# A change to a kernel

A Trainium2 kernel in Tile for eight cores. Each change is traced through the code before it is run; then its result is given, and at the end why.

## The inputs

From the reference program:

~~~python
D_MODEL = 1024
BATCH = 1
SEQ = 512
DEPTH = 1
D_MIX = D_MODEL
D_HGRN = D_MIX // 2
HGRN_HEAD_DIM = 128
HGRN_HEADS = D_HGRN // HGRN_HEAD_DIM
HGRN_CHUNK = 64
D_ATTN = D_MIX - D_HGRN
ATTN_HEAD_DIM = 64
ATTN_HEADS = D_ATTN // ATTN_HEAD_DIM
DILATED_PATTERNS = ((128, 1), (512, 4), (2048, 16))
D_IN_PROJ = 4 * D_HGRN + 3 * D_ATTN
N_EXPERTS = 32
TOP_K = 4
D_EXPERT = D_MODEL
SWIGLU_ALPHA = 1.702
SWIGLU_LIMIT = 7.0
MOE_BLOCK = 128
NORM_EPS = 1e-6
kernel_name = 'hymba_hgrn2_dilated_moe_block'
_drawn_inputs = setup_float32
def setup_float32(seed: int = 0) -> dict:
    key = jax.random.key(0)
    ks = jax.random.split(key, 16)
    f32 = jnp.float32
    nrm = lambda k, shape, scale: jax.random.normal(k, shape, f32) * scale
    return {
        'x': jax.random.normal(ks[0], (BATCH, SEQ, D_MODEL), f32),
        'norm1_g': 1.0 + nrm(ks[1], (DEPTH, D_MODEL), 0.02),
        'w_in': nrm(ks[2], (DEPTH, D_MODEL, D_IN_PROJ), D_MODEL ** -0.5),
        'hgrn_lb_logits': nrm(ks[3], (DEPTH + 1, D_HGRN), 0.5),
        'hgrn_norm_g': 1.0 + nrm(ks[4], (DEPTH, D_HGRN), 0.02),
        'attn_norm_g': 1.0 + nrm(ks[5], (DEPTH, D_ATTN), 0.02),
        'w_out': nrm(ks[6], (DEPTH, D_MIX, D_MODEL), D_MIX ** -0.5),
        'norm2_g': 1.0 + nrm(ks[7], (DEPTH, D_MODEL), 0.02),
        'router_w': nrm(ks[8], (DEPTH, D_MODEL, N_EXPERTS), D_MODEL ** -0.5),
        'router_b': nrm(ks[9], (DEPTH, N_EXPERTS), 0.01),
        'w_up': nrm(ks[10], (DEPTH, N_EXPERTS, D_MODEL, 2 * D_EXPERT), D_MODEL ** -0.5),
        'b_up': nrm(ks[11], (DEPTH, N_EXPERTS, 2 * D_EXPERT), 0.01),
        'w_down': nrm(ks[12], (DEPTH, N_EXPERTS, D_EXPERT, D_MODEL), D_EXPERT ** -0.5),
        'b_down': nrm(ks[13], (DEPTH, N_EXPERTS, D_MODEL), 0.01),
        'final_norm_g': 1.0 + nrm(ks[14], (D_MODEL,), 0.02),
    }
def setup_float32(seed=0):
    import zlib
    import numpy as np
    out = dict(_drawn_inputs(seed))
    spreads = {}
    factors = {'hgrn_norm_g': 3.163, 'b_up': 8.0, 'b_down': 8.0, 'final_norm_g': 2.872}
    for name, (base, spread) in spreads.items():
        noise = np.random.default_rng([zlib.crc32(name.encode()), seed]).standard_normal(out[name].shape)
        drawn = base * np.exp(spread * noise) if base else spread * noise
        out[name] = __import__('jax').numpy.asarray(drawn.astype(out[name].dtype))
    for name, factor in factors.items():
        out[name] = (out[name] * factor).astype(out[name].dtype)
    return out
def setup_inputs():
    return {k: jnp.asarray(v).astype(jnp.bfloat16) for k, v in setup_float32(0).items()}
~~~

## The kernel

This version passes the check below.

~~~python
import numpy as np
import ml_dtypes
import concourse.bass as bass
import concourse.tile as tile
from concourse import mybir
F32 = mybir.dt.float32
BF16 = mybir.dt.bfloat16
F16 = mybir.dt.float16
U8 = mybir.dt.uint8
ALU = mybir.AluOpType
ACTF = mybir.ActivationFunctionType
AX = mybir.AxisListType
NP_BF16 = ml_dtypes.bfloat16
EPS = 1e-6
LOG_FLOOR = float(np.exp(-10.0))
P = 128
GROUPS = [list(range(8))]
def input_shard_spec():
    s8 = ("core_a", "core_b", "hbm")
    return {
        "w_up": (None, s8, None, None),
        "b_up": (None, s8, None),
        "w_down": (None, s8, None, None),
    }
def _consts():
    q = np.arange(P)[:, None]
    k = np.arange(P)[None, :]
    def logc(off):
        d = q - k + off
        c = ((d >= 0) & (d <= 128)).astype(np.float64)
        c += (d >= 0) & (d % 4 == 0)
        c += (d >= 0) & (d % 16 == 0)
        return np.where(c > 0, 8.0 * np.log(np.maximum(c, 1e-9)), -1e9)
    far, prev, diag = logc(256), logc(128), logc(0)
    amask = np.concatenate([far, far, prev, diag], axis=1).astype(np.float32)
    causal = (q <= k).astype(np.uint8)
    causal4 = np.tile(causal, (1, 4))
    ustrict = (q < k).astype(NP_BF16)
    ones = np.ones((P, P), NP_BF16)
    iota1 = np.tile(np.arange(1, P + 1)[None, :], (P, 1)).astype(NP_BF16)
    sel = np.zeros((P, 4, 64), NP_BF16)
    for p in range(P):
        for t in range(4):
            sel[p, t, t * 16 + p % 16] = 1
    ident = np.eye(P).astype(NP_BF16)
    cb = np.concatenate([ident, ustrict, ones, iota1, sel.reshape(P, 256)], axis=1)
    identf = np.eye(P).astype(np.float32)
    cf = np.concatenate([amask, identf], axis=1)
    return cb, cf, causal4
def kernel(tc, ins, outs):
    nc = tc.nc
    out = outs[0]
    V, S, G, T, SP = nc.vector, nc.scalar, nc.gpsimd, nc.tensor, nc.sync
    cb_np, cf_np, cu_np = _consts()
    cb_d = nc.inline_tensor(cb_np, name="cb")
    cf_d = nc.inline_tensor(cf_np, name="cf")
    cu_d = nc.inline_tensor(cu_np, name="cu")
    x_d = ins["x"][0]
    w_in_d = ins["w_in"][0]
    pid = nc.partition_id()
    import contextlib
    with contextlib.ExitStack() as es, nc.allow_non_contiguous_dma("small strided loads"), nc.allow_low_precision("16-bit pipeline"):
        wpool = es.enter_context(tc.sbuf_pool(name="wexp", bufs=2))
        cpool = es.enter_context(tc.sbuf_pool(name="const", bufs=1))
        ppool = es.enter_context(tc.psum_pool(name="psum", bufs=1))
        wox = contextlib.ExitStack()
        wopool = wox.enter_context(tc.sbuf_pool(name="wo", bufs=1, side="right"))
        mix = contextlib.ExitStack()
        def ps(tag, shape, dt=F32, bufs=2):
            return ppool.tile(shape, dt, name=tag, tag=tag, bufs=bufs)
        S.preload_act_table_set("natural_log_exp_and_others")
        cb = cpool.tile([P, 768], BF16, name="cbt")
        ident = cb[:, 0:128]
        ustrict = cb[:, 128:256]
        ones = cb[:, 256:384]
        iota1 = cb[:, 384:512]
        sel = cb[:, 512:768].rearrange("p (t c) -> p t c", t=4)
        identf = cpool.tile([P, P], F32, name="identf")
        identh = cpool.tile([P, P], F16, name="identh")
        xres = cpool.tile([64, 1024], BF16, name="xres")
        gcat = cpool.tile([P, 8], BF16, name="gcat")
        g2 = cpool.tile([P, 8], BF16, name="g2")
        gcatf = cpool.tile([P, 8], F32, name="gcatf")
        g2f = cpool.tile([P, 8], F32, name="g2f")
        rw = cpool.tile([P, 8, 32], BF16, name="rw")
        rwf = cpool.tile([P, 8, 32], F32, name="rwf")
        rbb = cpool.tile([64, 32], BF16, name="rbb")
        bdn = cpool.tile([32, 1024], BF16, name="bdn")
        bur = cpool.tile([32, 256], BF16, name="bur")
        bu = cpool.tile([P, 2, 32], F32, name="bu")
        x1 = cpool.tile([64, 1024], F32, name="x1")
        eps = cpool.tile([P, 1], F32, name="eps")
        mhalf = cpool.tile([P, 1], F32, name="mhalf")
        V.memset(eps[:], EPS)
        G.memset(mhalf[:], -0.5)
        def rsqrt_act(o, i, tmp):
            S.activation(tmp, i, ACTF.Ln, bias=eps[0 : i.shape[0], :])
            S.activation(o, tmp, ACTF.Exp, scale=-0.5)
        def rsqrt(o, i):
            G.tensor_scalar(o, i, EPS, None, ALU.add)
            G.tensor_tensor(o, o, mhalf[0 : o.shape[0], :], ALU.pow)
        mpool = mix.enter_context(tc.sbuf_pool(name="mix", bufs=1))
        xt = mpool.tile([P, 4, 1024], BF16, name="xt")
        w_in = mpool.tile([P, 8, 576], BF16, name="w_in")
        w_inh = w_in[:].bitcast(F16)
        cf = mpool.tile([P, 512], F32, name="cft")
        cu = mpool.tile([P, 512], U8, name="cut")
        g1 = mpool.tile([P, 8], BF16, name="g1")
        lbl = mpool.tile([P, 2], BF16, name="lbl")
        w_out = wopool.tile([P, 8, 1024], BF16, name="w_out")
        S.dma_start(out=cb[:, 0:128], in_=cb_d[:, 0:128])
        S.dma_start(out=g1[:], in_=ins["norm1_g"][0].rearrange("(k p) -> p k", p=P))
        for c in range(4):
            SP.dma_start(out=xt[:, c, :], in_=x_d[c * 128 : (c + 1) * 128, :])
        head = pid // 2
        offs = [(512 + head * 128, 0, 128), (head * 128, 128, 128), (2048 + pid * 64, 256, 64), (2560 + pid * 64, 320, 64),
                (1024 + pid * 64, 384, 64), (3072 + pid * 64, 448, 64), (1536 + pid * 64, 512, 64)]
        w_in_v = w_in_d.rearrange("(k p) c -> p k c", p=P)
        for off, o, n in offs:
            SP.dma_start(out=w_in[:, :, o : o + n], in_=w_in_v[:, :, bass.ds(off, n)])
        G.dma_start(out=lbl[:], in_=ins["hgrn_lb_logits"][:, :].rearrange("l c -> c l")[bass.ds(head * 128, 128), :])
        G.dma_start(out=cf[:], in_=cf_d[:, 0:512])
        G.dma_start(out=cu[:], in_=cu_d[:, :])
        G.dma_start(out=cb[:, 128:768], in_=cb_d[:, 128:768])
        wov = ins["w_out"][0].rearrange("(k p) c -> p k c", p=P)
        for k in range(0, 8, 4):
            SP.dma_start(out=w_out[:, k : k + 4, :], in_=wov[:, k : k + 4, :])
        SP.dma_start(out=gcat[:, 0:4], in_=ins["hgrn_norm_g"][0].rearrange("(k p) -> p k", p=P))
        SP.dma_start(out=gcat[:, 4:8], in_=ins["attn_norm_g"][0].rearrange("(k p) -> p k", p=P))
        SP.dma_start(out=g2[:], in_=ins["norm2_g"][0].rearrange("(k p) -> p k", p=P))
        SP.dma_start(out=rw[:], in_=ins["router_w"][0].rearrange("(k p) c -> p k c", p=P))
        SP.dma_start(out=rbb[:], in_=ins["router_b"][:, :].broadcast_to([64, 32]))
        SP.dma_start(out=bdn[:], in_=ins["b_down"][0])
        SP.dma_start(out=bur[:], in_=ins["b_up"][0].rearrange("e (m c) -> (e m) c", m=8))
        x_own = x_d.rearrange("(t s j) d -> t s j d", t=4, s=8)
        for t in range(4):
            SP.dma_start(out=xres[t * 16 : (t + 1) * 16, :], in_=x_own[t, bass.ds(pid, 1), :, :].rearrange("s j d -> (s j) d"))
        wu, wd, wq, gates = [], [], [], []
        def alloc_expert(pu, pd_):
            wu.append(pu.tile([P, 8, 2048], BF16, name="wu", tag="wu"))
            wd.append(pd_.tile([P, 8, 1024], BF16, name="wd", tag="wd"))
        alloc_expert(wpool, wpool)
        alloc_expert(wpool, wpool)
        sync_dep = mybir.DependencyInfo(mybir.DependencyClass.Sync, mybir.DependencyReason.DATA)
        def wdma(o, i):
            one = SP.dma_start(out=o, in_=i)
            if len(wq) >= 4:
                tc.add_manual_dep(one.ins, wq[-4].ins.name, sync_dep, reason="weight stream depth")
            for n, after in gates:
                if len(wq) == n:
                    tc.add_manual_dep(one.ins, after.ins.name, sync_dep, reason="exchange first")
            wq.append(one)
        def load_up(e):
            uv = ins["w_up"][0, e].rearrange("(k p) c -> p k c", p=P)
            for k in range(8):
                wdma(wu[e][:, k, :], uv[:, k, :])
        def load_down(e):
            dv = ins["w_down"][0, e].rearrange("(k p) c -> p k c", p=P)
            for k in range(0, 8, 2):
                wdma(wd[e][:, k : k + 2, :], dv[:, k : k + 2, :])
        def load_expert(e):
            load_up(e)
            load_down(e)
        ssq = mpool.tile([P, 4], F32, name="ssq")
        r1 = mpool.tile([P, 4], F32, name="r1")
        lnt = mpool.tile([P, 4], F32, name="lnt")
        junk = mpool.tile([P, 1024], BF16, name="junk")
        g1f = mpool.tile([P, 8], F32, name="g1f")
        onesf = mpool.tile([P, P], F32, name="onesf")
        xT = mpool.tile([P, 8, 512], BF16, name="xT")
        V.memset(onesf[:], 1.0)
        V.tensor_copy(identf[:], ident)
        V.tensor_copy(identh[:], ident)
        V.tensor_copy(g1f[:], g1[:])
        for c in range(4):
            S.activation(junk[:], xt[:, c, :], ACTF.Square, scale=1.0 / 32, accum_out=ssq[:, c : c + 1])
            pt = ps("tp", [P, 1024], BF16)
            for k in range(8):
                T.transpose(pt[:, k * 128 : (k + 1) * 128], xt[:, c, k * 128 : (k + 1) * 128], ident)
            V.tensor_copy(xT[:, :, c * 128 : (c + 1) * 128], pt[:].rearrange("p (k t) -> p k t", k=8))
        rsqrt_act(r1[:], ssq[:], lnt[:])
        prb = ps("y", [P, 512])
        for c in range(4):
            dg = mpool.tile([P, P], F32, name="dg", tag="dg", bufs=2)
            V.tensor_scalar(dg[:], identf[:], r1[:, c : c + 1], None, ALU.mult)
            T.matmul(prb[:, c * 128 : (c + 1) * 128], onesf[:], dg[:], start=True, stop=True)
        rB = mpool.tile([P, 512], F32, name="rB")
        S.copy(rB[:], prb[:])
        def scale_w(eng, o, n):
            eng.tensor_tensor(w_inh[:, :, o : o + n], w_in[:, :, o : o + n], g1f[:].unsqueeze(2).broadcast_to([P, 8, n]), ALU.mult)
        G.tensor_tensor(w_inh[:, 0:4, 0:128], w_in[:, 0:4, 0:128], g1f[:, 0:4].unsqueeze(2).broadcast_to([P, 4, 128]), ALU.mult)
        V.tensor_tensor(w_inh[:, 4:8, 0:128], w_in[:, 4:8, 0:128], g1f[:, 4:8].unsqueeze(2).broadcast_to([P, 4, 128]), ALU.mult)
        scale_w(G, 128, 128)
        scale_w(G, 256, 128)
        scale_w(G, 384, 192)
        def proj(o):
            p_ = ps("mm", [P, 512], bufs=4)
            for k in range(8):
                T.matmul(p_[:], w_inh[:, k, o : o + 128], xT[:, k, :], start=k == 0, stop=k == 7)
            return p_
        lb = mpool.tile([P, 4], F32, name="lb")
        G.tensor_tensor(lb[:, 3:4], lbl[:, 1:2], lbl[:, 0:1], ALU.subtract)
        S.activation(lb[:, 3:4], lb[:, 3:4], ACTF.Exp)
        V.tensor_scalar(lb[:, 3:4], lb[:, 3:4], 1.0, None, ALU.add)
        V.reciprocal(lb[:, 0:1], lb[:, 3:4])
        V.tensor_scalar(lb[:, 1:2], lb[:, 0:1], -1.0, 1.0, ALU.mult, ALU.add)
        V.tensor_scalar(lb[:, 2:3], lb[:, 0:1], -1.0, None, ALU.add)
        lbf = mpool.tile([P, 1], F32, name="lbf")
        V.tensor_scalar(lbf[:], lb[:, 0:1], LOG_FLOOR, None, ALU.max)
        pf = proj(0)
        sig = mpool.tile([P, 512], F32, name="sig")
        lf = mpool.tile([P, 512], F32, name="lf")
        bb = mpool.tile([P, 512], F32, name="bb")
        V.tensor_tensor(sig[:], pf[:], rB[:], ALU.mult)
        S.activation(sig[:], sig[:], ACTF.Exp, scale=-1.0)
        S.activation(sig[:], sig[:], ACTF.Ln, bias=onesf[:, 0:1])
        S.activation(sig[:], sig[:], ACTF.Exp, scale=-1.0)
        S.activation(lf[:], sig[:], ACTF.Ln, scale=lb[:, 1:2], bias=lbf[:])
        V.tensor_tensor_scan(bb[:], onesf[:, 0:1].broadcast_to([P, 512]), lf[:], 0.0, ALU.mult, ALU.add)
        ksb = mpool.tile([P, 512], F16, name="ksb")
        G.tensor_scalar(ksb[:], sig[:], lb[:, 2:3], lb[:, 1:2], ALU.mult, ALU.add)
        pq = proj(128)
        qsb = mpool.tile([P, 512], F16, name="qsb")
        V.tensor_tensor(qsb[:], pq[:], rB[:], ALU.mult)
        pa = proj(256)
        aq = mpool.tile([64, 512], F16, name="aq")
        ak = mpool.tile([64, 512], F16, name="ak")
        V.tensor_tensor(aq[:], pa[0:64, :], rB[0:64, :], ALU.mult)
        V.tensor_tensor(ak[:], pa[64:128, :], rB[64:128, :], ALU.mult)
        vav = mpool.tile([P, 4, 128], F16, name="vav")
        gr = mpool.tile([P, 4, 64], F32, name="gr")
        sg = mpool.tile([P, 4, 64], F32, name="sg")
        for c2 in range(2):
            p_ = ps("mm", [P, 2, 256], bufs=4)
            for c in range(2):
                for k in range(8):
                    t0 = (c2 * 2 + c) * 128
                    T.matmul(p_[:, c, 0:192], xT[:, k, t0 : t0 + 128], w_inh[:, k, 384:576], start=k == 0, stop=k == 7)
            rb2 = r1[:, c2 * 2 : c2 * 2 + 2].unsqueeze(2)
            V.tensor_tensor(vav[:, c2 * 2 : c2 * 2 + 2, :], p_[:, :, 0:128], rb2.broadcast_to([P, 2, 128]), ALU.mult)
            V.tensor_tensor(gr[:, c2 * 2 : c2 * 2 + 2, :], p_[:, :, 128:192], rb2.broadcast_to([P, 2, 64]), ALU.mult)
        S.activation(sg[:], gr[:], ACTF.Exp, scale=-1.0)
        S.activation(sg[:], sg[:], ACTF.Ln, bias=onesf[:, 0:1])
        S.activation(sg[:], sg[:], ACTF.Exp, scale=-1.0)
        G.tensor_tensor(sg[:], sg[:], gr[:], ALU.mult)
        mx = mpool.tile([P, 4], F32, name="mx")
        rs = mpool.tile([P, 4], F32, name="rs")
        pao = ps("y", [P, 512])
        def attend(i):
            n = (i + 1) * 128
            pS = ps("mm", [P, 512], bufs=4)
            T.matmul(pS[:, 0:n], aq[:, i * 128 : (i + 1) * 128], ak[:, 0:n], start=True, stop=True)
            sb_ = mpool.tile([P, 512], F32, name="sS", tag="sS", bufs=2)
            V.tensor_tensor_reduce(sb_[:, 0:n], pS[:, 0:n], cf[:, 512 - n : 512], -0.125, 1e30, ALU.add, ALU.min, mx[:, i : i + 1])
            pb = mpool.tile([P, 512], F16, name="pb", tag="pb", bufs=2)
            S.activation(pb[:, 0:n], sb_[:, 0:n], ACTF.Exp, scale=-1.0, bias=mx[:, i : i + 1], accum_out=rs[:, i : i + 1])
            pt = ps("tp", [P, 512], F16)
            for j in range(i + 1):
                T.transpose(pt[:, j * 128 : (j + 1) * 128], pb[:, j * 128 : (j + 1) * 128], identh[:])
            pbT = mpool.tile([P, 512], F16, name="pbT", tag="pbT", bufs=2)
            V.tensor_copy(pbT[:, 0:n], pt[:, 0:n])
            for j in range(i + 1):
                T.matmul(pao[:, i * 64 : (i + 1) * 64], pbT[:, j * 128 : (j + 1) * 128], vav[:, j, 64:128], start=j == 0, stop=j == i)
        lv = {}
        for B in (256, 128, 64, 32, 16):
            n = 512 // (2 * B)
            dd = mpool.tile([P, 512], F32, name="dd", tag="dd", bufs=2)
            pp = mpool.tile([P, 512], F16, name=f"pp{B}")
            v4 = lambda t: t[:].rearrange("p (n h b) -> p n h b", n=n, h=2)
            bv, dv, pv_, qv, kv = v4(bb), v4(dd), v4(pp), v4(qsb), v4(ksb)
            cc = bv[:, :, 0, B - 1 : B].broadcast_to([P, n, B])
            V.tensor_tensor(dv[:, :, 0, :], cc, bv[:, :, 0, :], ALU.subtract)
            V.tensor_tensor(dv[:, :, 1, :], bv[:, :, 1, :], cc, ALU.subtract)
            S.activation(pp[:], dd[:], ACTF.Exp)
            V.tensor_tensor(pv_[:, :, 0, :], kv[:, :, 0, :], pv_[:, :, 0, :], ALU.mult)
            V.tensor_tensor(pv_[:, :, 1, :], qv[:, :, 1, :], pv_[:, :, 1, :], ALU.mult)
            lv[B] = pp
            if B in (128, 64, 32, 16):
                attend({128: 0, 64: 1, 32: 2, 16: 3}[B])
        dd = mpool.tile([P, 512], F32, name="dd", tag="dd", bufs=2)
        bv = bb[:].rearrange("p (n b) -> p n b", n=32)
        V.tensor_tensor(dd[:].rearrange("p (n b) -> p n b", n=32), bv, bv[:, :, 7:8].broadcast_to([P, 32, 16]), ALU.subtract)
        eq = mpool.tile([P, 512], F32, name="eq")
        ek = mpool.tile([P, 512], F32, name="ek")
        S.activation(eq[:], dd[:], ACTF.Exp)
        S.activation(ek[:], dd[:], ACTF.Exp, scale=-1.0)
        G.tensor_tensor(eq[:], eq[:], qsb[:], ALU.mult)
        V.tensor_tensor(ek[:], ek[:], ksb[:], ALU.mult)
        pd = ps("mm", [P, 512], bufs=4)
        po1 = ps("mm", [P, 512], bufs=4)
        po2 = ps("mm", [P, 512], bufs=4)
        for c in range(2):
            T.matmul(po1[:, c * 256 : (c + 1) * 256], lv[256][:, c * 128 : (c + 1) * 128], lv[256][:, 256:512], start=True, stop=True)
        T.matmul(po2[:, 0:128], lv[128][:, 0:128], lv[128][:, 128:256], start=True, stop=True)
        T.matmul(po2[:, 128:256], lv[128][:, 256:384], lv[128][:, 384:512], start=True, stop=True)
        for c in range(4):
            T.matmul(pd[:, c * 128 : (c + 1) * 128], ek[:, c * 128 : (c + 1) * 128], eq[:, c * 128 : (c + 1) * 128], start=True, stop=True)
        for B in (64, 32, 16):
            for g in range(512 // (2 * B)):
                s0 = g * 2 * B
                c, r = s0 // 128, s0 % 128
                T.matmul(pd[r : r + B, s0 + B : s0 + 2 * B], lv[B][:, s0 : s0 + B], lv[B][:, s0 + B : s0 + 2 * B], start=True, stop=True)
        Ad = mpool.tile([P, 512], F16, name="Ad")
        A1 = mpool.tile([P, 512], F16, name="A1")
        A2 = mpool.tile([P, 256], F16, name="A2")
        G.memset(Ad[:], 0.0)
        V.copy_predicated(Ad[:], cu[:], pd[:])
        S.copy(A1[:], po1[:])
        S.copy(A2[:], po2[:, 0:256])
        pay = mpool.tile([P, 4, 132], F16, name="pay")
        payb = pay[:, :, 128:132].bitcast(BF16)
        rss = mpool.tile([P, 4], F32, name="rss")
        G.memset(pay[:, :, 130:132], 0.0)
        pho = ps("y", [P, 512])
        blk = {
            (0, 0): Ad[:, 0:128], (1, 1): Ad[:, 128:256], (2, 2): Ad[:, 256:384], (3, 3): Ad[:, 384:512],
            (0, 1): A2[:, 0:128], (2, 3): A2[:, 128:256],
            (0, 2): A1[:, 0:128], (0, 3): A1[:, 128:256], (1, 2): A1[:, 256:384], (1, 3): A1[:, 384:512],
        }
        for i in range(4):
            for s in range(i + 1):
                T.matmul(pho[:, i * 64 : (i + 1) * 64], blk[(s, i)], vav[:, s, 0:64], start=s == 0, stop=s == i)
        for i in range(4):
            S.activation(junk[:, 0:64], pho[:, i * 64 : (i + 1) * 64], ACTF.Square, scale=128.0**-0.5, accum_out=rss[:, i : i + 1])
        V.tensor_tensor(pay[:, :, 0:64], pho[:, 0:256].rearrange("p (c v) -> p c v", c=4), sg[:], ALU.mult)
        V.tensor_copy(payb[:, :, 0], rss[:])
        V.tensor_tensor(payb[:, :, 1], rss[:], payb[:, :, 0], ALU.subtract)
        V.reciprocal(rs[:], rs[:])
        rs8 = mpool.tile([P, 4], F32, name="rs8")
        V.tensor_scalar(rs8[:], rs[:], 0.125, None, ALU.mult)
        sa = mpool.tile([P, 4], F32, name="sa")
        for i in range(4):
            S.activation(junk[:, 0:64], pao[:, i * 64 : (i + 1) * 64], ACTF.Square, scale=rs8[:, i : i + 1], accum_out=sa[:, i : i + 1])
        rsqrt_act(sa[:], sa[:], lnt[:])
        V.tensor_tensor(sa[:], sa[:], rs[:], ALU.mult)
        pay_done = V.tensor_tensor(pay[:, :, 64:128], pao[:, 0:256].rearrange("p (c v) -> p c v", c=4), sa[:].unsqueeze(2).broadcast_to([P, 4, 64]), ALU.mult)
        orx = cpool.tile([64, 8, 132], F16, name="orx")
        with tc.collective(replica_groups=GROUPS, shared_outs=[orx[:]], sems=1) as cc_:
            (rv,) = cc_.sems
            inc = cc_.remote_dma_broadcast_einops(orx[:], pay[:], remote_sem=rv, rearrange="R (S j) t c -> S (t j) R c")
            cc_.wait_inc(rv, inc, acquire=[orx[:]])
        gates.append((5, pay_done))
        mix.close()
        epool = es.enter_context(tc.sbuf_pool(name="moe", bufs=1, reuse_waits="tile"))
        wu.append(epool.tile([P, 8, 2048], BF16, name="wu2"))
        mpool = epool
        V.tensor_copy(gcatf[:], gcat[:])
        V.tensor_copy(g2f[:], g2[:])
        G.tensor_tensor(rwf[:], rw[:], g2f[:].unsqueeze(2).broadcast_to([P, 8, 32]), ALU.mult)
        rh = cpool.tile([64, 4], F32, name="rh")
        rl = cpool.tile([64, 4], F32, name="rl")
        orb = orx[:, :, 128:132].bitcast(BF16)
        V.tensor_reduce(rh[:], orb[:, :, 0:2].rearrange("p (h t) o -> p h t o", t=2), AX.XY, ALU.add)
        rsqrt_act(rh[:], rh[:], rl[:])
        on = epool.tile([64, 512], F16, name="on")
        for h in range(4):
            V.tensor_scalar(on[:, h * 128 : (h + 1) * 128].rearrange("p (t v) -> p t v", t=2), orx[:, 2 * h : 2 * h + 2, 0:64], rh[:, h : h + 1], None, ALU.mult)
        onT = epool.tile([P, 8, 64], F16, name="onT")
        oa = epool.tile([64, 512], F16, name="oa")
        V.tensor_copy(oa[:].rearrange("p (r v) -> p r v", r=8), orx[:, :, 64:128])
        for hf, src in ((1, oa), (0, on)):
            pt = ps("tp", [P, 512], F16)
            for k in range(4):
                T.transpose(pt[:, k * 64 : (k + 1) * 64], src[:, k * 128 : (k + 1) * 128], identh[0:64, 0:64])
            V.tensor_tensor(onT[:, hf * 4 : hf * 4 + 4, :], pt[:, 0:256].rearrange("p (k t) -> p k t", k=4), gcatf[:, hf * 4 : hf * 4 + 4].unsqueeze(2).broadcast_to([P, 4, 64]), ALU.mult)
        s2 = cpool.tile([64, 4], F32, name="s2")
        junk = mpool.tile([64, 512], BF16, name="junk2")
        h2T = mpool.tile([P, 8, 64], F32, name="h2T")
        pr = ps("y", [P, 512])
        for hf in range(2):
            py = ps("mm", [P, 512], bufs=4)
            for i, k in enumerate((4, 5, 6, 7, 0, 1, 2, 3)):
                T.matmul(py[0:64, :], onT[:, k, :], w_out[:, k, hf * 512 : (hf + 1) * 512], start=i == 0, stop=i == 7)
            V.tensor_tensor(x1[:, hf * 512 : (hf + 1) * 512], py[0:64, :], xres[:, hf * 512 : (hf + 1) * 512], ALU.add)
            S.activation(junk[:], x1[:, hf * 512 : (hf + 1) * 512], ACTF.Square, scale=1.0 / 32, accum_out=s2[:, hf : hf + 1])
        V.tensor_tensor(s2[:, 2:3], s2[:, 0:1], s2[:, 1:2], ALU.add)
        rsqrt_act(s2[:, 2:3], s2[:, 2:3], s2[:, 3:4])
        h2p = epool.tile([64, 1024], F16, name="h2p")
        V.tensor_scalar(h2p[:, 0:512], x1[:, 0:512], s2[:, 2:3], None, ALU.mult)
        S.activation(h2p[:, 512:1024], x1[:, 512:1024], ACTF.Copy, scale=s2[:, 2:3])
        hall = epool.tile([P, 4, 1024], F16, name="hall")
        gall = epool.tile([P, 4, 32], F16, name="gall")
        with tc.collective(replica_groups=GROUPS, shared_outs=[hall[:], gall[:]], sems=2) as cc_:
            rv, rg = cc_.sems
            spread = "R (t j) d -> S (R j) t d"
            inc = cc_.remote_dma_broadcast_einops(hall[:], h2p[:], remote_sem=rv, repeat=spread, sizes={"t": 4})
            for k in range(8):
                T.transpose(pr[:, k * 64 : (k + 1) * 64], x1[:, k * 128 : (k + 1) * 128], identf[0:64, 0:64])
            V.tensor_copy(h2T[:].rearrange("p k t -> p (k t)"), pr[:])
            pl = ps("y", [P, 512])
            for k in range(8):
                T.matmul(pl[0:64, 0:32], h2T[:, k, :], rwf[:, k, :], start=k == 0, stop=k == 7)
            lg = epool.tile([64, 32], F32, name="lg")
            V.scalar_tensor_tensor(lg[:], pl[0:64, 0:32], s2[:, 2:3], rbb[:], ALU.mult, ALU.add)
            t8 = cpool.tile([64, 8], F32, name="t8")
            V.max(t8[:], lg[:])
            nm = cpool.tile([64, 4], F32, name="nm")
            V.tensor_scalar(nm[:, 0:1], t8[:, 0:1], -1.0, None, ALU.mult)
            ex = epool.tile([64, 32], F32, name="ex")
            last_exp = S.activation(ex[:], lg[:], ACTF.Exp, bias=nm[:, 0:1])
            gt = epool.tile([64, 32], F32, name="gt")
            V.scalar_tensor_tensor(gt[:], lg[:], t8[:, 3:4], ex[:], ALU.is_ge, ALU.mult, accum_out=nm[:, 1:2])
            V.reciprocal(nm[:, 2:3], nm[:, 1:2])
            gth = cpool.tile([64, 32], F16, name="gth")
            gates_done = V.tensor_scalar(gth[:], gt[:], nm[:, 2:3], None, ALU.mult)
            ing = cc_.remote_dma_broadcast_einops(gall[:], gth[:], remote_sem=rg, repeat=spread, sizes={"t": 4})
            cc_.wait_inc(rg, ing, acquire=[gall[:]])
            cc_.wait_inc(rv, inc, acquire=[hall[:]])
        wox.close()
        rpool = es.enter_context(tc.sbuf_pool(name="wd2", bufs=1, side="right", reuse_waits="tile"))
        wd.append(rpool.tile([P, 8, 1024], BF16, name="wd2"))
        gates.append((11, gates_done))
        load_expert(0)
        load_expert(1)
        load_expert(2)
        alloc_expert(wpool, wpool)
        tc.keep_in_program_order(S.preload_act_table_set("sigmoid_and_others"))
        gbT = mpool.tile([32, 64], F16, name="gbT")
        pt = ps("tp", [P, 512], F16)
        T.transpose(pt[0:32, 0:64], gth[:], identh[0:64, 0:64])
        V.tensor_copy(gbT[:], pt[0:32, 0:64])
        for hf in range(2):
            py = ps("mm", [P, 512], bufs=4)
            T.matmul(py[0:64, :], gbT[:], bdn[:, hf * 512 : (hf + 1) * 512], start=True, stop=True)
            V.tensor_tensor(x1[:, hf * 512 : (hf + 1) * 512], py[0:64, :], x1[:, hf * 512 : (hf + 1) * 512], ALU.add)
        pt = ps("tp", [P, 512], BF16)
        for pr_ in range(2):
            T.transpose(pt[:, pr_ * 32 : pr_ * 32 + 32], bur[:].rearrange("p (j t) -> p t j", t=2)[:, pr_, :], ident[0:32, 0:32])
        V.tensor_copy(bu[:], pt[:, 0:64].rearrange("p (t m) -> p t m", t=2))
        big = wpool.tile([P, 8, 2048], BF16, name="big", tag="wu")
        def bigv(i):
            return big[:, 2 * i : 2 * i + 2, :].rearrange("p a (b c) -> p (a b) c", b=2)
        fgb = epool.tile([64, 1024], BF16, name="fgb")
        SP.dma_start(out=fgb[:], in_=ins["final_norm_g"][:].unsqueeze(0).broadcast_to([64, 1024]))
        gsp = epool.tile([P, 4, 4], F16, name="gsp")
        V.tensor_copy(gsp[:], gall[:, :, bass.ds(pid * 4, 4)])
        mk = epool.tile([P, 4, 4], BF16, name="mk")
        mp = epool.tile([P, 4, 4], BF16, name="mp")
        V.tensor_scalar(mk[:], gsp[:], 0.0, None, ALU.is_gt)
        V.memset(mp[:, 0, :], 0.0)
        for c in range(1, 4):
            V.tensor_tensor(mp[:, c, :], mp[:, c - 1, :], mk[:, c - 1, :], ALU.add)
        pp_ = ps("y", [P, 512])
        T.matmul(pp_[:, 0:16], ustrict, mk[:].rearrange("p c e -> p (c e)"), start=True, stop=False)
        T.matmul(pp_[:, 0:16], ones, mp[:].rearrange("p c e -> p (c e)"), start=False, stop=True)
        pos = epool.tile([P, 4, 4], F32, name="pos")
        V.scalar_tensor_tensor(pos[:].rearrange("p c e -> p (c e)"), pp_[:, 0:16], 1.0, mk[:].rearrange("p c e -> p (c e)"), ALU.add, ALU.mult)
        Ss = epool.tile([P, 4, 4, 128], BF16, name="Ss", tag="Ss")
        for e in range(4):
            for c in range(4):
                V.tensor_scalar(Ss[:, c, e, :], iota1, pos[:, c, e : e + 1], None, ALU.is_equal)
        XT = epool.tile([P, 4, 8, 128], F16, name="XT")
        def gather(e):
            for kh in range(2):
                pg = ps("mm", [P, 512], bufs=4)
                for k in range(4):
                    for c in range(4):
                        k0 = (kh * 4 + k) * 128
                        T.matmul(pg[:, k * 128 : (k + 1) * 128], hall[:, c, k0 : k0 + 128], Ss[:, c, e, :], start=c == 0, stop=c == 3)
                V.tensor_tensor(XT[:, e, kh * 4 : kh * 4 + 4, :], pg[:].rearrange("p (k s) -> p k s", k=4), g2f[:, kh * 4 : kh * 4 + 4].unsqueeze(2).broadcast_to([P, 4, 128]), ALU.mult)
        gather(0)
        pgs = ps("y", [P, 512])
        gs = epool.tile([P, 4], F32, name="gs")
        STt = epool.tile([P, 4, 512], BF16, name="STt")
        for e in range(4):
            for c in range(4):
                T.matmul(pgs[:, e : e + 1], Ss[:, c, e, :], gsp[:, c, e : e + 1], start=c == 0, stop=c == 3)
            pt = ps("tp", [P, 512], BF16)
            for c in range(4):
                T.transpose(pt[:, c * 128 : (c + 1) * 128], Ss[:, c, e, :], ident)
            S.copy(STt[:, e, :], pt[:])
        V.tensor_copy(gs[:], pgs[:, 0:4])
        Ysb = bigv(3)
        for e in range(4):
            if e == 1:
                load_expert(3)
            uv = wu[e][:].rearrange("p k (m j t) -> p k m t j", m=8, t=2)
            hid = epool.tile([P, 8, 128], BF16, name="hid", tag="hid", bufs=2)
            for mg in range(2):
                pgl = ps("mm", [P, 512], bufs=4)
                pli = ps("mm", [P, 512], bufs=4)
                for t_, pt_ in ((0, pgl), (1, pli)):
                    for m in range(4):
                        for k in range(8):
                            T.matmul(pt_[:, m * 128 : (m + 1) * 128], uv[:, k, mg * 4 + m, t_, :], XT[:, e, k, :], start=k == 0, stop=k == 7)
                gg = epool.tile([P, 4, 128], BF16, name="gg", tag="gg", bufs=2)
                ll = epool.tile([P, 4, 128], BF16, name="ll", tag="ll", bufs=2)
                sgm = epool.tile([P, 4, 128], BF16, name="sgm", tag="sgm", bufs=2)
                for m in range(4):
                    col = e * 8 + mg * 4 + m
                    V.tensor_scalar(gg[:, m, :], pgl[:, m * 128 : (m + 1) * 128], bu[:, 0, col : col + 1], 7.0, ALU.add, ALU.min)
                    V.tensor_scalar(ll[:, m, :], pli[:, m * 128 : (m + 1) * 128], bu[:, 1, col : col + 1], 7.0, ALU.add, ALU.min)
                S.activation(sgm[:], gg[:], ACTF.Sigmoid, scale=1.702)
                V.tensor_scalar(ll[:], ll[:], -7.0, 1.0, ALU.max, ALU.add)
                V.tensor_tensor(gg[:], gg[:], ll[:], ALU.mult)
                V.tensor_tensor(hid[:, mg * 4 : (mg + 1) * 4, :], gg[:], sgm[:], ALU.mult)
            if e < 3:
                gather(e + 1)
            for hf in range(2):
                py = ps("y", [P, 512])
                for m in range(8):
                    T.matmul(py[:], hid[:, m, :], wd[e][:, m, hf * 512 : (hf + 1) * 512], start=m == 0, stop=m == 7)
                S.activation(Ysb[:, e, hf * 512 : (hf + 1) * 512], py[:], ACTF.Copy, scale=gs[:, e : e + 1])
        ysb = bigv(2)
        for c in range(4):
            for hf in range(2):
                py = ps("mm", [P, 512], bufs=4)
                for e in range(4):
                    T.matmul(py[:], STt[:, e, c * 128 : (c + 1) * 128], Ysb[:, e, hf * 512 : (hf + 1) * 512], start=e == 0, stop=e == 3)
                if hf == 0:
                    V.tensor_copy(ysb[:, c, 0:512], py[:])
                else:
                    S.copy(ysb[:, c, 512:1024], py[:])
        yrx = bigv(0)
        with tc.collective(replica_groups=GROUPS, shared_outs=[yrx], sems=1) as cc_:
            (rv,) = cc_.sems
            inc = cc_.remote_dma_broadcast_einops(yrx, ysb, remote_sem=rv, rearrange="R (S j) t d -> S (R j) t d")
            cc_.wait_inc(rv, inc, acquire=[yrx])
        x2 = epool.tile([64, 1024], F32, name="x2", tag="Ss")
        s3 = epool.tile([64, 4], F32, name="s3")
        jk = epool.tile([64, 512], BF16, name="jk")
        for hf in range(2):
            py = ps("mm", [P, 512], bufs=4)
            for t in range(4):
                T.matmul(py[0:64, :], sel[:, t, :], yrx[:, t, hf * 512 : (hf + 1) * 512], start=t == 0, stop=t == 3)
            V.tensor_tensor(x2[:, hf * 512 : (hf + 1) * 512], py[0:64, :], x1[:, hf * 512 : (hf + 1) * 512], ALU.add)
            S.activation(jk[:], x2[:, hf * 512 : (hf + 1) * 512], ACTF.Square, scale=1.0 / 32, accum_out=s3[:, hf : hf + 1])
        V.tensor_tensor(s3[:, 2:3], s3[:, 0:1], s3[:, 1:2], ALU.add)
        rsqrt(s3[:, 2:3], s3[:, 2:3])
        of = epool.tile([64, 1024], BF16, name="of")
        V.scalar_tensor_tensor(of[:], x2[:], s3[:, 2:3], fgb[:], ALU.mult, ALU.mult)
        fin = bigv(1)
        with tc.collective(replica_groups=GROUPS, shared_outs=[fin], sems=1) as cc_:
            (rv,) = cc_.sems
            inc = cc_.remote_dma_broadcast_einops(fin, of[:], remote_sem=rv, repeat="R (t j) d -> S (R j) t d", sizes={"t": 4})
            cc_.wait_inc(rv, inc, acquire=[fin])
        SP.dma_start(out=out[0].rearrange("(t p) d -> p t d", p=P), in_=fin)
~~~

## The check

Each version is built for the chip and then run in the instruction-level simulator with its race detector on. The run must end, and the outputs must be finite and agree with the reference within bounds. A version can fail by a data race, a semaphore race, a deadlock, NaN or inf, wrong values, a read of memory that it has not written, or a refusal by the build. The simulator fills memory that was never written with NaN and refuses most reads of bytes that still belong to an earlier tile. Tile gives a tile its slot at its first write; tiles of one tag take their slots in the order in which the code first writes them, while other ready work may be reordered; a deadlock over slots is found when the kernel is built.

## Change 1, to the kernel above

~~~diff
--- before.py
+++ after.py
@@ -152,8 +152,8 @@
             wq.append(one)
         def load_up(e):
             uv = ins["w_up"][0, e].rearrange("(k p) c -> p k c", p=P)
-            for k in range(8):
-                wdma(wu[e][:, k, :], uv[:, k, :])
+            for j in range(0, 2048, 256):
+                wdma(wu[e][:, :, j : j + 256], uv[:, :, j : j + 256])
         def load_down(e):
             dv = ins["w_down"][0, e].rearrange("(k p) c -> p k c", p=P)
             for k in range(0, 8, 2):
@@ -261,23 +261,7 @@
             V.tensor_copy(pbT[:, 0:n], pt[:, 0:n])
             for j in range(i + 1):
                 T.matmul(pao[:, i * 64 : (i + 1) * 64], pbT[:, j * 128 : (j + 1) * 128], vav[:, j, 64:128], start=j == 0, stop=j == i)
-        lv = {}
-        for B in (256, 128, 64, 32, 16):
-            n = 512 // (2 * B)
-            dd = mpool.tile([P, 512], F32, name="dd", tag="dd", bufs=2)
-            pp = mpool.tile([P, 512], F16, name=f"pp{B}")
-            v4 = lambda t: t[:].rearrange("p (n h b) -> p n h b", n=n, h=2)
-            bv, dv, pv_, qv, kv = v4(bb), v4(dd), v4(pp), v4(qsb), v4(ksb)
-            cc = bv[:, :, 0, B - 1 : B].broadcast_to([P, n, B])
-            V.tensor_tensor(dv[:, :, 0, :], cc, bv[:, :, 0, :], ALU.subtract)
-            V.tensor_tensor(dv[:, :, 1, :], bv[:, :, 1, :], cc, ALU.subtract)
-            S.activation(pp[:], dd[:], ACTF.Exp)
-            V.tensor_tensor(pv_[:, :, 0, :], kv[:, :, 0, :], pv_[:, :, 0, :], ALU.mult)
-            V.tensor_tensor(pv_[:, :, 1, :], qv[:, :, 1, :], pv_[:, :, 1, :], ALU.mult)
-            lv[B] = pp
-            if B in (128, 64, 32, 16):
-                attend({128: 0, 64: 1, 32: 2, 16: 3}[B])
-        dd = mpool.tile([P, 512], F32, name="dd", tag="dd", bufs=2)
+        dd = mpool.tile([P, 512], F32, name="dd", tag="dd0")
         bv = bb[:].rearrange("p (n b) -> p n b", n=32)
         V.tensor_tensor(dd[:].rearrange("p (n b) -> p n b", n=32), bv, bv[:, :, 7:8].broadcast_to([P, 32, 16]), ALU.subtract)
         eq = mpool.tile([P, 512], F32, name="eq")
@@ -286,6 +270,39 @@
         S.activation(ek[:], dd[:], ACTF.Exp, scale=-1.0)
         G.tensor_tensor(eq[:], eq[:], qsb[:], ALU.mult)
         V.tensor_tensor(ek[:], ek[:], ksb[:], ALU.mult)
+        lv = {}
+        nb = mpool.tile([P, 1], F32, name="nb")
+        for B in (256, 128, 64, 32, 16):
+            n = 512 // (2 * B)
+            dd = mpool.tile([P, 512], F32, name="dd", tag="dd", bufs=2)
+            pp = mpool.tile([P, 512], F16, name=f"pp{B}")
+            v4 = lambda t: t[:].rearrange("p (n h b) -> p n h b", n=n, h=2)
+            bv, dv, pv_, qv, kv = v4(bb), v4(dd), v4(pp), v4(qsb), v4(ksb)
+            cc = bv[:, :, 0, B - 1 : B].broadcast_to([P, n, B])
+            if B == 256:
+                V.tensor_scalar(nb[:], bb[:, 255:256], -1.0, None, ALU.mult)
+                S.activation(pp[:, 0:256], bb[:, 0:256], ACTF.Exp, scale=-1.0, bias=bb[:, 255:256])
+                S.activation(pp[:, 256:512], bb[:, 256:512], ACTF.Exp, bias=nb[:])
+            else:
+                E = G if B in (32, 16) else V
+                E.tensor_tensor(dv[:, :, 0, :], cc, bv[:, :, 0, :], ALU.subtract)
+                E.tensor_tensor(dv[:, :, 1, :], bv[:, :, 1, :], cc, ALU.subtract)
+                S.activation(pp[:], dd[:], ACTF.Exp)
+            V.tensor_tensor(pv_[:, :, 0, :], kv[:, :, 0, :], pv_[:, :, 0, :], ALU.mult)
+            V.tensor_tensor(pv_[:, :, 1, :], qv[:, :, 1, :], pv_[:, :, 1, :], ALU.mult)
+            lv[B] = pp
+            if B in (128, 64, 32, 16):
+                attend({128: 0, 64: 1, 32: 2, 16: 3}[B])
+        pay = mpool.tile([P, 4, 132], F16, name="pay")
+        V.reciprocal(rs[:], rs[:])
+        rs8 = mpool.tile([P, 4], F32, name="rs8")
+        V.tensor_scalar(rs8[:], rs[:], 0.125, None, ALU.mult)
+        sa = mpool.tile([P, 4], F32, name="sa")
+        for i in range(4):
+            S.activation(junk[:, 0:64], pao[:, i * 64 : (i + 1) * 64], ACTF.Square, scale=rs8[:, i : i + 1], accum_out=sa[:, i : i + 1])
+        rsqrt_act(sa[:], sa[:], lnt[:])
+        V.tensor_tensor(sa[:], sa[:], rs[:], ALU.mult)
+        V.tensor_tensor(pay[:, :, 64:128], pao[:, 0:256].rearrange("p (c v) -> p c v", c=4), sa[:].unsqueeze(2).broadcast_to([P, 4, 64]), ALU.mult)
         pd = ps("mm", [P, 512], bufs=4)
         po1 = ps("mm", [P, 512], bufs=4)
         po2 = ps("mm", [P, 512], bufs=4)
@@ -307,7 +324,6 @@
         V.copy_predicated(Ad[:], cu[:], pd[:])
         S.copy(A1[:], po1[:])
         S.copy(A2[:], po2[:, 0:256])
-        pay = mpool.tile([P, 4, 132], F16, name="pay")
         payb = pay[:, :, 128:132].bitcast(BF16)
         rss = mpool.tile([P, 4], F32, name="rss")
         G.memset(pay[:, :, 130:132], 0.0)
@@ -324,16 +340,7 @@
             S.activation(junk[:, 0:64], pho[:, i * 64 : (i + 1) * 64], ACTF.Square, scale=128.0**-0.5, accum_out=rss[:, i : i + 1])
         V.tensor_tensor(pay[:, :, 0:64], pho[:, 0:256].rearrange("p (c v) -> p c v", c=4), sg[:], ALU.mult)
         V.tensor_copy(payb[:, :, 0], rss[:])
-        V.tensor_tensor(payb[:, :, 1], rss[:], payb[:, :, 0], ALU.subtract)
-        V.reciprocal(rs[:], rs[:])
-        rs8 = mpool.tile([P, 4], F32, name="rs8")
-        V.tensor_scalar(rs8[:], rs[:], 0.125, None, ALU.mult)
-        sa = mpool.tile([P, 4], F32, name="sa")
-        for i in range(4):
-            S.activation(junk[:, 0:64], pao[:, i * 64 : (i + 1) * 64], ACTF.Square, scale=rs8[:, i : i + 1], accum_out=sa[:, i : i + 1])
-        rsqrt_act(sa[:], sa[:], lnt[:])
-        V.tensor_tensor(sa[:], sa[:], rs[:], ALU.mult)
-        pay_done = V.tensor_tensor(pay[:, :, 64:128], pao[:, 0:256].rearrange("p (c v) -> p c v", c=4), sa[:].unsqueeze(2).broadcast_to([P, 4, 64]), ALU.mult)
+        pay_done = V.tensor_tensor(payb[:, :, 1], rss[:], payb[:, :, 0], ALU.subtract)
         orx = cpool.tile([64, 8, 132], F16, name="orx")
         with tc.collective(replica_groups=GROUPS, shared_outs=[orx[:]], sems=1) as cc_:
             (rv,) = cc_.sems
@@ -445,19 +452,42 @@
         T.matmul(pp_[:, 0:16], ones, mp[:].rearrange("p c e -> p (c e)"), start=False, stop=True)
         pos = epool.tile([P, 4, 4], F32, name="pos")
         V.scalar_tensor_tensor(pos[:].rearrange("p c e -> p (c e)"), pp_[:, 0:16], 1.0, mk[:].rearrange("p c e -> p (c e)"), ALU.add, ALU.mult)
+        V.tensor_tensor(mp[:, 0, :], mp[:, 3, :], mk[:, 3, :], ALU.add)
+        T.matmul(pp_[:, 32:36], ones, mp[:, 0, :], start=True, stop=True)
+        cnt = epool.tile([P, 4], mybir.dt.int32, name="cnt")
+        V.tensor_scalar(cnt[:], pp_[:, 32:36], 1.0, 128.0, ALU.max, ALU.min)
+        why = "clamped to 1..128 on the vector engine"
+        engs = (mybir.EngineType.PE, mybir.EngineType.Activation, mybir.EngineType.DVE)
+        _, nv = nc.values_load_multi_w_load_instructions(cnt[0:1, 0:4], engines=engs, min_val=1, max_val=128, skip_runtime_bounds_check_because=why)
+        shp = {}
+        for eng in (T, S, V):
+            regs = [eng.shape_register(e) for e in range(4)]
+            one = eng.move_shape(regs, [[(1, nv[e])] for e in range(4)])
+            shp[eng] = (regs, one)
+        def dyn(eng, e, ap):
+            return ap.shape_from_register(shp[eng][0][e])
         Ss = epool.tile([P, 4, 4, 128], BF16, name="Ss", tag="Ss")
         for e in range(4):
             for c in range(4):
                 V.tensor_scalar(Ss[:, c, e, :], iota1, pos[:, c, e : e + 1], None, ALU.is_equal)
-        XT = epool.tile([P, 4, 8, 128], F16, name="XT")
+        XT = epool.tile([P, 4, 8, 128], BF16, name="XT")
         def gather(e):
             for kh in range(2):
                 pg = ps("mm", [P, 512], bufs=4)
                 for k in range(4):
+                    k0 = (kh * 4 + k) * 128
                     for c in range(4):
-                        k0 = (kh * 4 + k) * 128
-                        T.matmul(pg[:, k * 128 : (k + 1) * 128], hall[:, c, k0 : k0 + 128], Ss[:, c, e, :], start=c == 0, stop=c == 3)
-                V.tensor_tensor(XT[:, e, kh * 4 : kh * 4 + 4, :], pg[:].rearrange("p (k s) -> p k s", k=4), g2f[:, kh * 4 : kh * 4 + 4].unsqueeze(2).broadcast_to([P, 4, 128]), ALU.mult)
+                        T.matmul(dyn(T, e, pg[:, k * 128 : (k + 1) * 128]), hall[:, c, k0 : k0 + 128], dyn(T, e, Ss[:, c, e, :]), start=c == 0, stop=c == 3)
+                for k in range(4):
+                    kk = kh * 4 + k
+                    src = pg[:, k * 128 : (k + 1) * 128]
+                    if k % 2 == 0:
+                        V.tensor_scalar(dyn(V, e, XT[:, e, kk, :]), dyn(V, e, src), g2f[:, kk : kk + 1], None, ALU.mult)
+                    else:
+                        S.activation(dyn(S, e, XT[:, e, kk, :]), dyn(S, e, src), ACTF.Copy, scale=g2f[:, kk : kk + 1])
+        hold = [tc.issue_after(one.ins) for _, one in shp.values()]
+        for h_ in hold:
+            es.enter_context(h_)
         gather(0)
         pgs = ps("y", [P, 512])
         gs = epool.tile([P, 4], F32, name="gs")
@@ -470,6 +500,10 @@
                 T.transpose(pt[:, c * 128 : (c + 1) * 128], Ss[:, c, e, :], ident)
             S.copy(STt[:, e, :], pt[:])
         V.tensor_copy(gs[:], pgs[:, 0:4])
+        ggs = [epool.tile([P, 4, 128], BF16, name=f"gg{i}") for i in range(2)]
+        lls = [epool.tile([P, 4, 128], BF16, name=f"ll{i}") for i in range(2)]
+        for t_ in ggs + lls:
+            G.memset(t_[:], 0.0)
         Ysb = bigv(3)
         for e in range(4):
             if e == 1:
@@ -479,28 +513,29 @@
             for mg in range(2):
                 pgl = ps("mm", [P, 512], bufs=4)
                 pli = ps("mm", [P, 512], bufs=4)
-                for t_, pt_ in ((0, pgl), (1, pli)):
-                    for m in range(4):
+                for m in range(4):
+                    for t_, pt_ in ((0, pgl), (1, pli)):
                         for k in range(8):
-                            T.matmul(pt_[:, m * 128 : (m + 1) * 128], uv[:, k, mg * 4 + m, t_, :], XT[:, e, k, :], start=k == 0, stop=k == 7)
-                gg = epool.tile([P, 4, 128], BF16, name="gg", tag="gg", bufs=2)
-                ll = epool.tile([P, 4, 128], BF16, name="ll", tag="ll", bufs=2)
+                            T.matmul(dyn(T, e, pt_[:, m * 128 : (m + 1) * 128]), uv[:, k, mg * 4 + m, t_, :], dyn(T, e, XT[:, e, k, :]), start=k == 0, stop=k == 7)
+                gg, ll = ggs[mg], lls[mg]
                 sgm = epool.tile([P, 4, 128], BF16, name="sgm", tag="sgm", bufs=2)
                 for m in range(4):
                     col = e * 8 + mg * 4 + m
-                    V.tensor_scalar(gg[:, m, :], pgl[:, m * 128 : (m + 1) * 128], bu[:, 0, col : col + 1], 7.0, ALU.add, ALU.min)
-                    V.tensor_scalar(ll[:, m, :], pli[:, m * 128 : (m + 1) * 128], bu[:, 1, col : col + 1], 7.0, ALU.add, ALU.min)
+                    V.tensor_scalar(dyn(V, e, gg[:, m, :]), dyn(V, e, pgl[:, m * 128 : (m + 1) * 128]), bu[:, 0, col : col + 1], 7.0, ALU.add, ALU.min)
+                    V.tensor_scalar(dyn(V, e, ll[:, m, :]), dyn(V, e, pli[:, m * 128 : (m + 1) * 128]), bu[:, 1, col : col + 1], 7.0, ALU.add, ALU.min)
                 S.activation(sgm[:], gg[:], ACTF.Sigmoid, scale=1.702)
-                V.tensor_scalar(ll[:], ll[:], -7.0, 1.0, ALU.max, ALU.add)
-                V.tensor_tensor(gg[:], gg[:], ll[:], ALU.mult)
-                V.tensor_tensor(hid[:, mg * 4 : (mg + 1) * 4, :], gg[:], sgm[:], ALU.mult)
+                tt = epool.tile([P, 4, 128], BF16, name="tt", tag="tt", bufs=2)
+                V.tensor_scalar(tt[:], ll[:], -7.0, 1.0, ALU.max, ALU.add)
+                V.tensor_tensor(tt[:], gg[:], tt[:], ALU.mult)
+                V.tensor_tensor(hid[:, mg * 4 : (mg + 1) * 4, :], tt[:], sgm[:], ALU.mult)
             if e < 3:
                 gather(e + 1)
-            for hf in range(2):
-                py = ps("y", [P, 512])
-                for m in range(8):
-                    T.matmul(py[:], hid[:, m, :], wd[e][:, m, hf * 512 : (hf + 1) * 512], start=m == 0, stop=m == 7)
-                S.activation(Ysb[:, e, hf * 512 : (hf + 1) * 512], py[:], ACTF.Copy, scale=gs[:, e : e + 1])
+            pys = [ps("y", [P, 512]) for _ in range(2)]
+            for m in range(8):
+                for hf in range(2):
+                    T.matmul(pys[hf][:], hid[:, m, :], wd[e][:, m, hf * 512 : (hf + 1) * 512], start=m == 0, stop=m == 7)
+            V.tensor_scalar(Ysb[:, e, 0:512], pys[0][:], gs[:, e : e + 1], None, ALU.mult)
+            S.activation(Ysb[:, e, 512:1024], pys[1][:], ACTF.Copy, scale=gs[:, e : e + 1])
         ysb = bigv(2)
         for c in range(4):
             for hf in range(2):
~~~

### Trace

1. The hunks in order:
   - `load_up` cuts `w_up` by 256-column strips instead of by k.
   - The HGRN level loop moves after `eq`/`ek`; the first `dd` gets tag `dd0`; `nb` is new; B=256 uses two activations; B=32 and 16 subtract on GpSimd.
   - The attention tail (`rs`, `rs8`, `sa`, `pay[:, :, 64:128]`) moves before `pd`; `pay_done` becomes the `payb[:, :, 1]` write.
   - A token count `cnt` goes to registers and shape registers on T, S and V; `XT` becomes BF16; `gather` uses `dyn` and splits evacuation between V and S; `issue_after` holds are added.
   - `gg`/`ll` become four named tiles zeroed by GpSimd; `tt` (tag `tt`, bufs=2) is new.
   - The two down-projection `y` tiles run together; V takes half of the evacuation.

2. `load_up`. For `j` = 0, 256, ..., 1792 there are eight transfers, each `[128, 8, 256]`, covering columns 0..2047 for all k. Still eight `wdma` calls, so `gates` at 5 and 11 meet the same positions in `wq`, and 5 still lies in expert 0's up loads. Every byte of `wu[e]` is written before matmuls read it, in the same `(k p) c` mapping. Closed.

3. B=256. Does the sign survive? The old first half was `cc - b`, with `cc = bb[:, 255]`; the new one is `Exp(-1*b + bb[:, 255])`. The old second half was `b - cc`; the new one is `Exp(b + nb)` with `nb = -bb[:, 255]`. Both agree, and the Trainium skill gives an activation as `func(scale * in + bias)`. `nb` is written before use. The B=256 `dd` is never written, so it takes no slot; `dv` is not read on that path. For B=128, 64, 32 and 16 `dd` alternates over two slots. GpSimd's operands at B=32 and 16 are `bb` and `dd`, both in SBUF, so no PSUM rule applies.

4. The moved tail. Does `rs` hold all columns before `V.reciprocal(rs[:], rs[:])`? `attend(3)` runs at B=16, the last trip, and the tail follows it; `rs[:, 0:4]` and `pao[:, 0:256]` are complete. `pay` is allocated ahead of its first write, and columns 0:64, 64:128, 128, 129 and 130:132 are all written. `pay_done` is now a write to one column, but the broadcast reads the whole tile and Tile orders every writer. As a gate this affects only weight timing. `pho` takes a `y` slot after `prb` and `pao`, two slots in turn.

5. The count. `mp[:, 0, :]` is overwritten with `mp[:, 3] + mk[:, 3]`, the sum over four chunks, after the earlier matmul read it; Tile orders that write after the read. `T.matmul(pp_[:, 32:36], ones, ..., start=True, stop=True)` clears written-bits in the bank, but the columns 0:16 group has already stopped, and the data stays. Values per partition are at most 4, exact in BF16; the sum is exact in fp32. The clamp gives 1..128 as int32, written by V and then loaded on PE, ACT and DVE. The write and its PSUM input are legal for VectorE.

6. `dyn` in `gather`. Take e=0 with, say, 60 tokens. Matmuls write `pg[:, k*128 : k*128+60]`; V reads even k and S odd k with 60; `XT[:, 0, kk, 0:60]` is written. The up matmul reads 60 columns of `XT` and writes 60 of `pt_`; V reads 60. Does anything read beyond 60? Only `gg` and `ll`, which are read whole; their tails are zero from `G.memset` or finite values of an earlier expert. `hid` is finite throughout. Slots beyond the count have zero columns in `Ss`, so `gs` is 0 there and `STt` too. With an empty expert the count is 1, and `Ss` gives zeros. Numerically closed. V and S on one `pg` bank are serialised by Tile's bank tracking.

7. In-place use of `ll`. The old code rewrote `ll`; the new one writes `tt`, keeping stale tails of `ll` within the first clamp. So `tt` needs its own space: `[P, 4, 128]` BF16 is 1024 bytes, times 2 bufs. How full is SBUF in this phase? The phase holds `wexp`, `const`, `moe` and the right-hand `wd2` at once.

8. The total in bytes per partition, before the change.
   - `wexp`: 2 * (32768 + 16384) = 98304.
   - `const`: 1536 + 512 + 256 + 2048 + four small 128 + 512 + 1024 + 64 + 2048 + 512 + 256 + 4096 + 64 + `orx` 2112 + five small 160 + `gth` 64 = 15392.
   - `moe`: `wu2` 32768; `on`, `onT`, `oa`, `junk2` 4096; `h2T`, `h2p` 4096; `hall` 8192; `gall` 256; `lg`, `ex`, `gt`, `gbT` 512; `fgb` 2048; `gsp`, `mk`, `mp`, `pos` 160; `Ss` (shared with `x2`) 4096; `XT` 8192; `gs` 32; `STt` 4096; `hid` 4096; `gg`, `ll`, `sgm` 6144; `s3` 32; `jk` 1024; `of` 2048. Sum 81888.
   - `wd2`: 16384.

   Total 211968, or 207.0 KiB. The Trainium skill gives 224 KiB less a 16 KiB DMA scratch, about 208 KiB or 212992 bytes. The earlier version fits with 1024 bytes spare, which agrees with `x2` borrowing the tag `Ss`.

9. The change in that phase: `gg0`, `gg1`, `ll0`, `ll1` at 1024 each replace 4096 of old slots, net 0; `XT` keeps its 2-byte size; `tt` adds 2048; `cnt` pads to 32. New total 214048, which is 1056 above 212992. No tile of `moe` was removed to pay for it, and `tt` has its own tag, so it shares no slot. In the mix phase the growth is `dd0` 2048 and `nb` 32 on about 200 KiB; that one fits.

10. Down projection. `pys` takes both `y` slots; `gather(e + 1)` uses `mm`, so no cycle appears. Each slot is its own bank, so interleaving `hf` inside `m` keeps the two accumulation groups apart. V and S each read one of them and write disjoint halves of `Ysb`.

11. Weighing. The data flow, the bits and the tails all close. The fault that stands is space: `tt` pushes the expert phase past the usable size by about 1 KiB, before anything runs. The uncertainty is whether the usable limit is exactly 208 KiB. The forecast is that the build finds no room in SBUF.

Verdict before the run: the build refuses it (chance of passing: 30 in 100).

### Result

The version was refused by the build.

~~~text
ValueError: Not enough space for pool "moe" with 82 kb per partition, max_allocated=0 in MemoryType.SB. There was 80.8125 kb per partition left
Pool allocated at kernel.py:393
~~~

## Trying a fix

Step 9 found it. Its `moe` sum, 81888 + 2048 + 32 = 83968 bytes, is the message's 82 kb; 80.8125 kb left is 82752, so 1216 are missing. One buffer of `tt` returns only 1024. `hid` can hold the intermediate instead, returning 2048.

~~~diff
--- before.py
+++ after.py
@@ -525,8 +525,8 @@
                     V.tensor_scalar(dyn(V, e, ll[:, m, :]), dyn(V, e, pli[:, m * 128 : (m + 1) * 128]), bu[:, 1, col : col + 1], 7.0, ALU.add, ALU.min)
                 S.activation(sgm[:], gg[:], ACTF.Sigmoid, scale=1.702)
-                tt = epool.tile([P, 4, 128], BF16, name="tt", tag="tt", bufs=2)
-                V.tensor_scalar(tt[:], ll[:], -7.0, 1.0, ALU.max, ALU.add)
-                V.tensor_tensor(tt[:], gg[:], tt[:], ALU.mult)
-                V.tensor_tensor(hid[:, mg * 4 : (mg + 1) * 4, :], tt[:], sgm[:], ALU.mult)
+                tt = hid[:, mg * 4 : (mg + 1) * 4, :]
+                V.tensor_scalar(tt, ll[:], -7.0, 1.0, ALU.max, ALU.add)
+                V.tensor_tensor(tt, gg[:], tt, ALU.mult)
+                V.tensor_tensor(tt, tt, sgm[:], ALU.mult)
             if e < 3:
                 gather(e + 1)
~~~

Without `tt` the pool needs 81920 bytes against 82752, so 832 stay free. The three VectorE writes have the same shape and BF16 rounding, each half of `hid` is final before the down matmuls, and `gg` and `ll` keep their finite tails. `hid` is now first written one step earlier, with its two slots as before. The main risk is a fault in the shape registers or `issue_after` holds that the refusal hid. Chance of passing: 77 in 100.

The patched version passed the check.

The run confirms that the pool fits and that nothing hidden behind the refusal fails (it was not run on a chip). The patch cures the fault for the check: the need shrinks by 2048 bytes. "first written one step earlier" is false; it is two VectorE instructions earlier, so the clamp in the first half now waits for the slot's earlier readers. One slot for `tt`, with `jk` sharing `junk2`'s slot, would also free 2048, untested.

## Why change 1 failed

The rule comes from the message: a pool must fit, with all its slots, in what the open pools leave. Before the change `moe` took 81888 bytes and 864 were spare, which protected these lines. The four named `gg` and `ll` tiles cost nothing net, but nothing paid for `tt` with two slots of its own. `dd0` and `nb` lie in the mix pool, closed before `moe` opens, and play no part.

On a chip. The build refuses this version, so no program exists and nothing reaches a chip.

The trace in hindsight. Steps 8 and 9 decided it, with their `moe` sum and its growth. Step 7's "So `tt` needs its own space" is false: the patch computes the same values in `hid`, leaves `gg` and `ll` untouched and passes. Step 6's answer "Only `gg` and `ll`" is too narrow: `sgm`, `tt`, `hid` and `Ysb` are also read beyond the count, and their tails are finite too. Step 8's "fits with 1024 bytes spare" is false: 864 were spare. Step 9's "1056 above 212992" is right as a subtraction, but 212992 is not the limit that the build applied. With `wexp` 98304, `const` 15392 and the right-hand 16384 the limit implied is 212832, 160 below the figure assumed. The result settles the doubt in step 11 over the exact limit. The patched version keeps the shape registers, the zeroed tails and the moved attention tail, and it passes, which supports steps 3 to 6 and 10.

To carry over. When a change adds or enlarges slots in a pool, add up that pool in padded bytes with all its slots, counting what was removed or shared, and compare the sum with what the other open pools leave.
